# A change to a kernel

A Trainium2 kernel in raw Bass. Each change is traced through the code before it is run; then its result is given, and at the end why.

## The inputs

From the reference program:

~~~python
D_MODEL = 1024
BATCH = 1
SEQ = 512
DEPTH = 1
CHUNK = 64
N_PREV_CHUNKS = 8
BAND_CHUNKS = N_PREV_CHUNKS + 1
N_HEADS = 16
HEAD_DIM = 64
D_ATTN = N_HEADS * HEAD_DIM
D_CONV = D_MODEL
CONV_WIDTH = 3
MAX_REL = 256
D_FF = 4 * D_MODEL
N_BRANCHES = 2
EPS = 1e-6
NEG_INF = -1e30
DEPTH_2 = 2
F32 = jnp.float32
N_MIXERS = 4
GRID_W = 64
MEM_LEN = 256
NORM_EPS = 1e-6
ATT_HEADS = 16
ATT_KV_HEADS = 4
ATT_HEAD_DIM = D_MODEL // ATT_HEADS
ATT_Q_W = ATT_HEADS * ATT_HEAD_DIM
ATT_KV_W = ATT_KV_HEADS * ATT_HEAD_DIM
ROPE_THETA = 10000.0
WINDOW = 128
ATT_BLOCK = 128
NA_ROWS_MAX = 8
NA_COLS = 16
NA_QCOLS = 16
NA_KCOLS = NA_QCOLS + NA_COLS
X_HEADS = 4
X_HEAD_DIM = 128
X_W = X_HEADS * X_HEAD_DIM
HG_KEY_DIM = 128
HG_HEADS = D_MODEL // HG_KEY_DIM
HG_VAL_DIM = D_MODEL // HG_HEADS
HG_W = HG_HEADS * HG_KEY_DIM
HG_CHUNK = 16
SSM_INNER = 2 * D_MODEL
SSM_HEAD_DIM = 64
SSM_HEADS = SSM_INNER // SSM_HEAD_DIM
SSM_GROUPS = 8
SSM_HEADS_PER_GROUP = SSM_HEADS // SSM_GROUPS
def setup_inputs(seed=0):
    out = dict(first_inputs(seed))
    for name, value in second_inputs(seed + 1).items():
        if name != "x":
            out[name + "_2"] = value
    return out
def setup_inputs(seed=0):
    import zlib
    import numpy as np
    out = dict(_drawn_inputs(seed))
    spreads = {}
    factors = {'q_norm_g': 8.0,
     'k_norm_g': 8.0,
     'conv_b': 4.901,
     'b_gate': 8.0,
     'mem_norm_g_2': 4.602,
     'a_sink_2': 8.0,
     'b_lb_logits_2': 60.632,
     'ffn_conv_b_2': 4.283,
     'b_norm_g_2': 8.0}
    for name, (base, spread) in spreads.items():
        noise = np.random.default_rng([zlib.crc32(name.encode()), seed]).standard_normal(out[name].shape)
        drawn = base * np.exp(spread * noise) if base else spread * noise
        out[name] = jnp.asarray(drawn.astype(out[name].dtype))
    for name, factor in factors.items():
        out[name] = (out[name] * factor).astype(out[name].dtype)
    return out
~~~

## The kernel

This version passes the check below. Parts that the changes do not touch are left out, as marked.

~~~python
import itertools
from contextlib import ExitStack
import numpy as np
import concourse.bass as bass
from concourse import mybir
F32 = mybir.dt.float32
F32R = mybir.dt.float32r
ALU = mybir.AluOpType
ACT = mybir.ActivationFunctionType
P = 128
T = 512
D = 1024
DT = D // P
BLOCKS = T // P
# ... lines 15 to 19 left out
BANKS = 4
# ... lines 21 to 26 left out
MEM = 256
# ... lines 28 to 34 left out
PLACED = {"conv": [0, 1] * 12, "a_in": [1, 2, 3, 0, 6, 1, 2, 3, 0, 1, 2, 3, 0, 1, 0, 1],
          "memk0": [0, 1, 0, 1], "memv0": [0, 1], "memk1": [0, 1, 0, 1], "memv1": [0, 1], "last1": [4, 5, 6, 7]}
WIDE = {"up0": (6,), "ffn_in0": (4, 5, 6), "ffn_in1": (4, 5, 6), "a_out": (4,), "b_in": (6, 5), "b_out": (4,)}
# ... lines 38 to 74 left out
        self.slots = cbs * kt // SLOT_TILES
# ... lines 76 to 83 left out
def place_accumulators(stages, names):
    last, turn = {}, 0
    for name in names:
        st = stages[name]
        st.banks, st.before = [], []
        for c in range(MEM // P if name.startswith("memv") else st.cbs):
            extra = BANKS <= c < BANKS + len(WIDE.get(name, ()))
            if extra:
                bank = WIDE[name][c - BANKS]
            elif name in PLACED:
                bank = PLACED[name][c]
            else:
                bank = turn % BANKS
# ... lines 97 to 104 left out
    def wait(self):
        if self.last is not None:
            self.eng.wait_ge(*self.last)
    def __call__(self, ins, sem=None):
        sem = self.own if sem is None else sem
# ... lines 110 to 117 left out
        self.first, self.tiles, self.second = first, tiles, second
    def __getitem__(self, index):
        _, k, cols = index
        return self.first[:, k, cols] if k < self.tiles else self.second[:, k - self.tiles, cols]
class Unit:
    def __init__(self, q, k, width, bias, scale, sink, v, out_part, out_cols, last, dst, bank, blocks, at=0, heads_bias=None):
        self.q, self.k, self.width, self.bias, self.scale, self.sink = q, k, width, bias, scale, sink
        self.first = 3 * P - width if sink else 0
        self.v, self.out_part, self.out_cols, self.last, self.dst = v, out_part, out_cols, last, dst
        self.heads_bias, self.bank, self.at, self.blocks = heads_bias, bank, at, blocks
def build(nc, stream, x_in, mem_in, consts_in, rope_in, params_in, masks_in, ext_in, out):
    stages = {}
# ... lines 130 to 138 left out
    with ExitStack() as ctx:
        def sem(name):
            return ctx.enter_context(nc.semaphore(name))
        KB = 1024
# ... lines 143 to 148 left out
        x_res = sb("x_res", [DT, T], 48 * KB)
# ... lines 150 to 152 left out
        at = 96 * KB + -(-4 * CONST_W // 32) * 32
# ... lines 154 to 167 left out
        at = (at + 511) // 512 * 512
# ... lines 169 to 176 left out
        def ar(name, shape, kb, dtype=F32):
            return sb(name, shape, arena + int(kb * KB), dtype)
# ... lines 179 to 238 left out
        def const(name, n=P):
            c = CONST_COLS[name]
            return consts[:, c:c + n]
        def param(name, i=0):
            c = PARAM_COLS[name]
            return params[:, c + i:c + i + 1]
        acc = [ctx.enter_context(nc.psum_tensor(f"acc{i}", [P, T], F32)) for i in range(BANKS)]
        ps_s = [ctx.enter_context(nc.psum_tensor(f"ps_s{i}", [P, T], F32)) for i in range(2)]
        ps_t = ctx.enter_context(nc.psum_tensor("ps_t", [P, T], F32))
        ps_o = ctx.enter_context(nc.psum_tensor("ps_o", [P, T], F32))
# ... lines 249 to 261 left out
        split_made = sem("split_made")
# ... lines 263 to 265 left out
        place_accumulators(stages, [name for name, _, _ in STAGES if name not in TOKENS])
        banks = [*acc, *ps_s, ps_o, ps_t]
        SCORE_BANKS = [4, 5, 2, 3]
# ... lines 269 to 304 left out
        v_ready = sem("v_ready")
        rope_half = sem("rope_half")
        s_ready = sem("s_ready")
        s_used = sem("s_used")
        p_ready = sem("p_ready")
        pn_ready = sem("pn_ready")
        pt_made = sem("pt_made")
        pt_ready = sem("pt_ready")
# ... lines 313 to 318 stand in the diff
        last_pre = sem("last_pre")
        last_root = sem("last_root")
        last_rstd = sem("last_rstd")
        last_scaled = [sem(f"last_scaled{i}") for i in range(2)]
        last_turned = sem("last_turned")
        last_x = sem("last_x")
        eps_made = sem("eps_made")
# ... lines 326 to 353 left out
        for pair in range(HEADS // 2):
            for t, parity in itertools.product(range(BLOCKS), range(2)):
                h, off = 2 * pair + parity, HEAD_DIM * parity
                cols, last = slice(t * P, (t + 1) * P), parity == 1 and t == BLOCKS - 1
                units1.append(Unit(
# ... lines 359 to 362 left out
                    bank=SCORE_BANKS[2 * (t % 2) + parity], blocks=range(t + 1), heads_bias=(h, t == 0)))
# ... lines 364 to 366 left out
                units_win.append(Unit(
                    q=q_win[off:off + HEAD_DIM, pair, cols], k=k_win[off:off + HEAD_DIM, kv // 2, lo * P:hi * P],
                    width=(hi - lo) * P, bias=consts[:, m:m + (hi - lo) * P], scale=1.0, sink=(param("sink", h), small["neg_sink"][:, h:h + 1], h),
                    v=[v_win[:, b, kv * HEAD_DIM:(kv + 1) * HEAD_DIM] for b in range(lo, hi)],
                    out_part=off, out_cols=(t * P, (t + 1) * P), last=last, dst=o2[:, pair, :],
                    bank=SCORE_BANKS[2 * (t % 2) + parity], blocks=range(lo, hi)))
        for layer in range(2):
            for h in range(X_HEADS):
                for t in range(BLOCKS):
                    units_x[layer].append(Unit(
                        q=xq[:, h, t * P:(t + 1) * P], k=mem_k[layer][:, h, :], width=MEM, bias=small["zero"][:].to_broadcast([P, MEM]),
                        scale=float(P) ** -0.5, sink=None, v=[mem_v[layer][:, b, h * P:(h + 1) * P] for b in range(MEM // P)],
                        out_part=0, out_cols=(t * P, (t + 1) * P), last=t == BLOCKS - 1,
                        dst=o2[:, h + (0 if layer else DT), :], bank=SCORE_BANKS[t // 2], blocks=range(MEM // P), at=t % 2 * MEM))
# ... lines 381 to 394 left out
        after = lambda turn_: turn_ + (turn_ % TURN != TURN - 1)
# ... lines 396 to 401 left out
        TOKEN_BANKS = [0, 1, 2, 3, 4, 5, 6, 0, 1, 2, 3, 4, 5, 6, 0, 1, 2, 3, 4, 5, 7, 6, 0, 1]
        token_bank = [banks[i] for i in TOKEN_BANKS]
        def token_free(i):
            before = [j for j in range(i) if TOKEN_BANKS[j] == TOKEN_BANKS[i]]
            return (stages[TOKENS[before[-1] // BLOCKS]].free, before[-1] % BLOCKS + 1) if before else None
        def token_made(i):
            g, b = divmod(i, BLOCKS)
# ... lines 409 to 414 stand in the diff
        ACT_SLOTS = range(stages["b_in"].first_slot + 11, stages["b_out"].first_slot + 7)
        block = ctx.enter_context(nc.Block())
        @block.sync
        def _(sp):
            sp.dma_start(w_raw[:, 0, :], stream[0]).then_inc(loaded[0], 16)
            for i, part in enumerate(map(slice, X_CUTS[:-1], X_CUTS[1:])):
                sp.dma_start(x_res[:, part, :], x_in[:, part, :]).then_inc(x_loaded[i], 16)
            sp.dma_start(w_raw[:, 1, :], stream[1]).then_inc(loaded[1], 16)
            sp.dma_start(consts[:], consts_in).then_inc(small_in, 16)
            for s in range(2, RING):
                sp.dma_start(w_raw[:, s, :], stream[s]).then_inc(loaded[s], 16)
            sp.dma_start(masks_f32[:], masks_in).then_inc(masks_loaded, 16)
            with sp.Fori(1, n_slots // RING, 1) as it:
                for s in range(RING):
                    sp.wait_ge(slot_done, it * RING + (s + 1 - RING))
                    sp.dma_start(w_raw[:, s, :], stream[bass.ds(it * RING + s, 1)].rearrange("a p n -> p (a n)"))\
                        .then_inc(loaded[s], 16)
# ... lines 432 to 438 stand in the diff
        def _(pool):
            def split(slot):
                s = slot % RING
                pool.wait_ge(loaded[s], 16 * (slot // RING + 1))
                raw = w_raw[:, s, :]
                hi = w_hi[:, s, :, :].rearrange("p t n -> p (t n)")
                lo = w_lo[:, s, :, :].rearrange("p t n -> p (t n)")
                if slot in ACT_SLOTS:
                    hi_done, first = act_hi, 2 * (slot - ACT_SLOTS[0])
                else:
                    hi_done, first = hi_made, 2 * (slot - len(ACT_SLOTS) * (slot > ACT_SLOTS[0]))
                    for half in (slice(0, D // 2), slice(D // 2, D)):
                        nc.gpsimd.tensor_copy(hi[:, half], raw[:, half]).then_inc(hi_made, 1)
                parts = 2 if slot < 2 else 4
                for i in range(parts):
                    part = slice(i * D // parts, (i + 1) * D // parts)
# ... lines 455 to 461 left out
            for name, tiles in {"ffn_in0": 4 * DT, "b_in": 5 * DT, "ffn_in1": 6 * DT}.items():
                held[stages[name].first_slot + 4] = (h_ready, tiles + 2)
# ... lines 464 to 468 left out
        def _(pe):
# ... lines 470 to 480 left out
            def three_passes(st, ps, s, t, x_hi, x_lo, k, cols, done=1):
# ... lines 482 to 484 left out
                mm = nc.tensor.matmul(ps, lo, x_hi[:, k, 0:cols], start=False, stop=(k == st.kt - 1))
                if t == SLOT_TILES - 1 and done:
                    mm.then_inc(slot_done, done)
            def bank_free(st, c):
# ... lines 489 to 491 left out
                elif st.name == "conv":
                    pe.wait_ge(stages["v1"].free, c + 3)
                elif st.name == "gate":
                    pe.wait_ge(s_used, n["unit"])
                elif c == BANKS and st.name not in ("a_out", "b_out"):
                    pe.wait_ge(s_used, n["unit"])
                    out_free()
            def products(st, c, x_hi, x_lo, ready=None):
                bank_free(st, c)
                for k in range(st.kt):
# ... lines 502 to 506 left out
                    three_passes(st, banks[st.banks[c]][:], (st.first_slot + tile // SLOT_TILES) % RING,
                                 tile % SLOT_TILES, x_hi, x_lo, k, T)
            def lead_step(st, k, x_hi, x_lo, cols=T, done=1):
                for c in range(BANKS):
                    tile = k * BANKS + c
# ... lines 512 to 515 left out
                    three_passes(st, banks[st.banks[c]][:, 0:cols], (st.first_slot + tile // SLOT_TILES) % RING,
                                 tile % SLOT_TILES, x_hi, x_lo, k, cols, done)
            def lead_first(st, x_hi, x_lo, halves, ready):
# ... lines 519 to 521 left out
                for c in range(BANKS):
                    bank_free(st, c)
                    ps = banks[st.banks[c]][:]
# ... lines 525 to 527 left out
                for c in range(BANKS):
                    nc.tensor.matmul(banks[st.banks[c]][:], w_hi[:, s, c, :], x_lo[:, 0, :], start=False, stop=False)
# ... lines 530 to 559 left out
            def sum_square(i, tiles, ones, cols=T, sq=square):
# ... lines 561 to 564 left out
                nc.tensor.matmul(ps_t[:, 0:cols], ones, sq[:, n["sq"] % sq.shape[1], 0:cols],
                                 start=(i == 0), stop=(i == tiles - 1)).then_inc(sq_used, 1)
# ... lines 567 to 570 left out
            def summed_norm(cols=T):
# ... lines 572 to 575 left out
                nc.tensor.matmul(ps_t[:, 0:cols], const("ones"), rstd_in[:, 0:cols], start=True, stop=True).then_inc(x_summed, 1)
# ... lines 577 to 579 left out
            def transpose_v(st, c, src, blocks=BLOCKS):
# ... lines 581 to 583 left out
                for b in range(blocks):
                    mm = nc.tensor.transpose(ps_t[:, b * P:(b + 1) * P], src[:, b * P:(b + 1) * P], const("ident"))
                mm.then_inc(vt_done, 1)
            def scores(units, j):
# ... lines 588 to 593 left out
                for u in pair:
                    nc.tensor.matmul(banks[u.bank][:, u.at:u.at + u.width], u.q, u.k, start=True, stop=True).then_inc(s_ready, 1)
            def attention(units, p, p_t, also, begun=False):
                u0 = n["unit"]
                def turn_both(j):
                    take_t(pt_ready, u0 + 2 * j + 2)
                    pe.wait_ge(pn_ready, u0 + 2 * j + 2)
                    for i in range(2):
                        src = p[:, (u0 + 2 * j + i) % P_BUFS, units[2 * j].first:]
                        for b in range(2):
                            cols = slice((2 * i + b) * P, (2 * i + b + 1) * P)
                            mm = nc.tensor.transpose(ps_t[:, cols], src[:, b * P:(b + 1) * P], const("ident"))
                    mm.then_inc(pt_made, 2)
                def turn(i):
# ... lines 608 to 611 left out
                    for b in range(u.width // P):
                        mm = nc.tensor.transpose(ps_t[:, b * P:(b + 1) * P], src[:, b * P:(b + 1) * P], const("ident"))
                    mm.then_inc(pt_made, 1)
                def weigh(turn_):
# ... lines 616 to 625 left out
                    for at, (lane, b, i) in enumerate(order):
# ... lines 627 to 629 left out
                        mm = nc.tensor.matmul(
# ... lines 631 to 633 left out
                        if at >= len(order) - lanes:
                            mm.then_inc(pv_done, len(g))
# ... lines 636 to 658 left out
            def tokens(g, x_hi, x_lo, ready, then):
                st = stages[TOKENS[g]]
                for s in range(st.slots):
                    slot = st.first_slot + s
                    pe.wait_ge(split_made, slot + 1)
                    for b in range(BLOCKS):
# ... lines 665 to 669 left out
                        for half in range(2):
# ... lines 671 to 673 left out
                            hi, lo = (w[:, slot % RING, BANKS * half:BANKS * (half + 1), :].rearrange("p t n -> p (t n)")
# ... lines 675 to 678 left out
                            mm = nc.tensor.matmul(out_, x_hi[:, k, cols], lo, start=False, stop=(k == st.kt - 1))
                        if b == BLOCKS - 1:
                            mm.then_inc(slot_done, 1)
                        elif s == st.slots - 1:
                            mm.then_inc(tok_made, 1)
                        then(s * BLOCKS + b)
            def first_sums(at):
# ... lines 686 to 688 left out
                if at == 10:
                    take_t(rms_tok_made, 1)
                    pe.wait_ge(rms_ready, 1)
                    for b in range(BLOCKS):
                        mm = nc.tensor.transpose(ps_t[:, b * P:(b + 1) * P], rms[:, b * P:(b + 1) * P], const("ident"))
                    mm.then_inc(rms_turned, 1)
            def turn_tokens(g, at):
                if at in (2, 4, 6, 8):
# ... lines 697 to 700 left out
                    for c in range(BANKS):
                        cols = slice(c * P, (c + 1) * P)
                        mm = nc.tensor.transpose(ps_t[:, cols], qk_tok[:, i % 2, cols], const("ident"))
                    mm.then_inc(qk_turned, 1)
# ... lines 705 to 729 left out
            def square_sums(src, last):
                for b in range(BLOCKS):
                    mm = nc.tensor.matmul(ps_t[:, b:b + 1], src[:, b * P:(b + 1) * P], const("ones")[:, 0:1],
                                          start=False, stop=last and b == BLOCKS - 1)
                return mm
            def turning(st, count):
                bank_free(st, 0)
                for _ in range(count):
                    nc.tensor.matmul(banks[st.banks[0]][:, 0:P], const("ones"), const("ident"), start=True, stop=True)
            def last_block(st, x_hi, x_lo, sq, then):
                tiles = st.cbs * st.kt
                block_tiles(st, tiles - st.kt, tiles - 3, x_hi, x_lo)
# ... lines 742 to 745 left out
                nc.tensor.matmul(ps_t[:, 0:BLOCKS], const("ones"), small["zero"][:].to_broadcast([P, BLOCKS]), start=True, stop=False)
                square_sums(rstd_in, False)
                block_tiles(st, tiles - 3, tiles, x_hi, x_lo)
# ... lines 749 to 754 left out
                for b in range(BLOCKS):
                    mm = nc.tensor.matmul(ps_o[:, b * P:(b + 1) * P], rstd[:, b:b + 1].to_broadcast([P, P]), const("ident"),
                                          start=True, stop=True)
                mm.then_inc(y_rstd, 1)
                turning(then, 9)
                n["o"] += 1
            def last_slot(st, s, blocks):
                slot = st.first_slot + s
                pe.wait_ge(split_made, slot + 1)
                for b in blocks:
# ... lines 765 to 770 stand in the diff
                            pe.wait_ge(hid_ready, FF2 + k + 1)
                        hi, lo = (w[:, slot % RING, BANKS * half:BANKS * (half + 1), :].rearrange("p t n -> p (t n)") for w in (w_hi, w_lo))
                        out_ = banks[st.banks[b]][:]
                        nc.tensor.matmul(out_, hid_hi[:, k, cols], hi, start=(k == 0), stop=False)
                        nc.tensor.matmul(out_, hid_lo[:, k, cols], hi, start=False, stop=False)
                        mm = nc.tensor.matmul(out_, hid_hi[:, k, cols], lo, start=False, stop=(k == st.kt - 1))
                    if s == st.slots - 1 and (b < BLOCKS - 1 or st.name == "last1"):
                        mm.then_inc(last_made, 1)
                    elif b == BLOCKS - 1 and not (st.name == "last1" and s >= st.slots - LAST_SLOTS):
                        mm.then_inc(slot_done, 1)
            def last_turn(b):
                for half in range(2):
                    bank = banks[stages["last0"].banks[2 * (b % 2) + half]]
# ... lines 784 to 790 stand in the diff
                    mm.then_inc(last_turned, 1)
            def last_blocks():
# ... lines 793 to 805 stand in the diff
                lead(st, h_hi, h_lo, waits_for(h_ready, n["h"]), halves=4 + 2 * layer)
                block_at(st, BANKS, h_hi, h_lo)
                block_tiles(st, (BANKS + 1) * DT, (BANKS + 1) * DT + DT // 2, h_hi, h_lo)
                summed_norm()
                block_tiles(st, (BANKS + 1) * DT + DT // 2, (BANKS + 2) * DT, h_hi, h_lo)
                for c in range(BANKS + 2, st.cbs):
                    block_at(st, c, h_hi, h_lo)
                n["h"] += DT
# ... lines 814 to 823 left out
            def mixer_out(st, x_hi, then, first=BANKS):
# ... lines 825 to 828 left out
            def both_norms(k):
                early_norm(k)
                if k == 6:
# ... lines 832 to 835 left out
                    nc.tensor.matmul(ps_t[:, 0:MEM], const("ones"), mem_sq[:, 0, 0:MEM], start=True, stop=True)
                    for b in range(MEM // P):
                        mm = nc.tensor.matmul(ps_t[:, MEM + b:MEM + b + 1], mem_sq[:, 0, b * P:(b + 1) * P], const("ones")[:, 0:1],
                                              start=True, stop=True)
                    mm.then_inc(x_summed, 1)
            lead(st, h_hi, h_lo, waits_for(h_ready, n["h"]), both_norms)
            n["h"] += DT
            for c in range(BANKS, XQ_FIRST):
# ... lines 844 to 848 left out
            def mem_values(st, first, end):
                for i in range(first, end):
# ... lines 851 to 856 left out
                    hi, lo = (w[:, slot % RING, BANKS * (k % 2):BANKS * (k % 2 + 1), :].rearrange("p t n -> p (t n)") for w in (w_hi, w_lo))
                    out_, cols = banks[st.banks[b]][:], slice(b * P, (b + 1) * P)
                    nc.tensor.matmul(out_, mem_hi[:, k, cols], hi, start=(k == 0), stop=False)
                    nc.tensor.matmul(out_, mem_lo[:, k, cols], hi, start=False, stop=False)
                    mm = nc.tensor.matmul(out_, mem_hi[:, k, cols], lo, start=False, stop=(k == st.kt - 1))
                    if k % 2 and b == MEM // P - 1:
                        mm.then_inc(slot_done, 1)
            also = {i: [] for i in range(-2, len(units_win) + len(units_x[0]))}
            def side_step(name, i):
                if name == "a_in":
                    block_tiles(st, i, i + 1, h_hi, h_lo)
                elif name.startswith("memv"):
# ... lines 869 to 876 left out
            def mem_ready():
                pe.wait_ge(stages["a_in"].free, stages["a_in"].cbs)
                for name in ("memk0", "memv0"):
                    pe.wait_ge(stages[name].free, len(stages[name].banks))
# ... lines 881 to 893 left out
            lead_tiles = BANKS * st.kt
# ... lines 895 to 898 left out
            mixer_out(st, o_hi2, stages["ffn_in0"], BANKS + 1)
# ... lines 900 to 929 left out
            def head_scores(h, part):
                qd, grow = (hg_qd_f, hg_qd_b), (hg_grow_f, hg_grow_b)
                def own(d, bank):
                    for b in range(BLOCKS):
                        cols = slice(b * P, (b + 1) * P)
                        mm = nc.tensor.matmul(bank[:, cols], grow[d][:, cols], qd[d][:, cols], start=True, stop=True)
                    mm.then_inc(hg_st, 1)
                def level(i, bank):
                    for b in range(BLOCKS):
# ... lines 939 to 943 left out
                        mm = nc.tensor.matmul(bank[:, cols], hg_level_k[:, i, cols], q_, start=True, stop=True)
                    mm.then_inc(hg_st, 1)
# ... lines 946 to 962 left out
            def head_keys(h, d):
                take_t(hg_ke, 2 * h + d + 1)
                for b in range(BLOCKS):
                    mm = nc.tensor.transpose(ps_t[:, b * P:(b + 1) * P], hg_block_k[d][:, b * P:(b + 1) * P], const("ident"))
                mm.then_inc(hg_ket, 1)
            def head_updates(h, d):
                bank = ps_s[1 - d]
# ... lines 970 to 972 left out
                for b in range(BLOCKS - 1):
                    src = b + d
                    mm = nc.tensor.matmul(bank[:, b * P:(b + 1) * P], [hg_ke_f, hg_ke_b][d][:, src, :], hg_v[:, src, :],
                                          start=True, stop=True)
                mm.then_inc(hg_u, 1)
            def head_sum(h):
                take_t(hg_log, h + 1)
                pe.wait_ge(sq_ready, n["sq"] + 1)
                nc.tensor.matmul(ps_t[:], const("ones"), ffn_tmp[:, 0, :], start=True, stop=True).then_inc(sq_used, 1)
                n["sq"] += 1
            def head_out(h):
                pe.wait_ge(hg_chain, h + 1)
                out_free()
                for b in range(BLOCKS):
# ... lines 987 to 992 left out
                    for i, (left, right) in enumerate(parts):
                        mm = nc.tensor.matmul(ps_o[:, cols], left, right, start=(i == 0), stop=(i == len(parts) - 1))
                mm.then_inc(hg_o, 1)
# ... lines 996 to 1035 left out
        def _(act):
# ... lines 1037 to 1065 left out
            def x_half(i, gain, dst=None):
                nc.scalar.activation(h_hi[:, i, :] if dst is None else dst, x_res[:, i, :], ACT.Copy, scale=gain(i)).then_inc(x_hi_made, 1)
            def x_square(i, dst=None):
# ... lines 1069 to 1072 left out
                nc.scalar.activation(dst, x_res[:, i, :], ACT.Square).then_inc(x_sq, 1)
# ... lines 1074 to 1076 left out
            def attention(units, p, p_t, also, between=None):
# ... lines 1078 to 1092 left out
                def take(i):
# ... lines 1094 to 1097 left out
                    nc.scalar.activation(p_t[:, b, turned(i):turned(i) + u.width], ps_t[:, 0:u.width], ACT.Copy).then_inc(pt_ready, 1)
                def take_both(j):
# ... lines 1100 to 1103 left out
                    nc.scalar.activation(p_t[:, b:b + 2, turned(2 * j):turned(2 * j) + T // 2], ps_t[:].rearrange("p (u n) -> p u n", u=2), ACT.Copy).then_inc(pt_ready, 2)
# ... lines 1105 to 1117 left out
                def out_of(j):
                    if units[2 * j + 1].last:
                        act.wait_ge(pv_done, u0 + 2 * j + 2)
                        nc.scalar.activation(units[2 * j + 1].dst, ps_o[:], ACT.Copy).then_inc(o_copied, 1)
# ... lines 1122 to 1138 left out
            for part, (first, end) in enumerate(zip(X_CUTS[:-1], X_CUTS[1:])):
# ... lines 1140 to 1142 left out
                for i in range(first, end):
                    nc.scalar.activation(h_hi[:, i, :], x_res[:, i, :], ACT.Copy, scale=param("norm1_g", i)).then_inc(x_hi_made, 1)
# ... lines 1145 to 1159 left out
            def take_tokens(i):
                g, b = divmod(i, BLOCKS)
                act.wait_ge(qk_turned, i + 1)
                nc.scalar.activation(qk[:, BANKS * g:BANKS * (g + 1), b * P:(b + 1) * P], ps_t[:].rearrange("p (c n) -> p c n", n=P),
                                     ACT.Copy, scale=param("q_g") if g < 2 else small["k_g8"][:]).then_inc(qk_ready, 1)
# ... lines 1165 to 1195 left out
            for i in range(2 * HALF):
# ... lines 1197 to 1202 left out
                nc.scalar.activation(u_hi[:, i % HALF, :], t_, ACT.Copy).then_inc(u_hi_made, 1)
# ... lines 1204 to 1206 left out
            def gelus(layer):
                for i in range(FF2):
# ... lines 1209 to 1212 left out
                    nc.scalar.activation(hid_hi[:, i, :], t_, ACT.Copy).then_inc(hid_hi_made, 1)
# ... lines 1214 to 1247 left out
            def mem_halves(tiles):
                for i in tiles:
                    nc.scalar.activation(mem_hi[:, i, :], mem[:, i, :], ACT.Copy, scale=param("mem_g", i)).then_inc(x_hi_made, 1)
            def take_memory(layer):
                st_ = stages[f"memv{layer}"]
                act.wait_ge(slot_done, st_.first_slot + st_.slots)
# ... lines 1254 to 1296 left out
            def head_keys(h, d):
# ... lines 1298 to 1300 left out
                nc.scalar.activation([hg_ke_f, hg_ke_b][d][:].rearrange("p b n -> p (b n)"), ps_t[:], ACT.Copy).then_inc(hg_ke, 1)
# ... lines 1302 to 1317 left out
            def round_slot(h, at):
                slot = ACT_SLOTS[0] + 5 * h + at
                if slot in ACT_SLOTS:
# ... lines 1321 to 1323 left out
                    for half in (slice(0, D // 2), slice(D // 2, D)):
                        nc.scalar.activation(hi[:, half], w_raw[:, s, half], ACT.Copy).then_inc(act_hi, 1)
            def heads_hi(first, end):
                act.wait_ge(slot_done, st.first_slot + st.slots)
                for i in range(first, end):
                    act.wait_ge(hg_normed, i + 1)
                    nc.scalar.activation(o_hi3[:, X_HEADS + i, 0:T], o2[:, X_HEADS + i, :], ACT.Copy).then_inc(o_hi_made, 1)
# ... lines 1331 to 1334 left out
            for h in range(HG_HEADS):
# ... lines 1336 to 1351 left out
                elif h == HG_HEADS - 1:
# ... lines 1353 to 1356 left out
                nc.scalar.activation(hg_v[:].rearrange("p b n -> p (b n)"), ps_t[:], ACT.Copy).then_inc(v_ready, 1)
# ... lines 1358 to 1371 left out
            head_square(HG_HEADS - 1)
            head_root()
            post_norm(stages["b_out"])
            next_input(lambda i: param("norm_g", 48 + i))
            gelus(1)
            def last_square(half, b):
                bank = banks[stages[f"last{half}"].banks[b]][:]
# ... lines 1379 to 1391 stand in the diff
                act.wait_ge(last_made, BLOCKS + b)
                last_square(1, b)
                act.wait_ge(last_sum, BLOCKS + b + 1)
# ... lines 1395 to 1400 stand in the diff
        @block.vector
        def _(dve):
            step = Order(dve, dve_own)
            n = {"y": 0, "rms": 0, "v": 0, "unit": 0, "o": 0, "x": 0, "x_hi": DT}
            def split(src, hi, lo, sem_, gain=None):
                step.wait()
                if gain is None:
# ... lines 1408 to 1419 left out
            def layer_input(src, gain, cols=T, tiles=range(DT)):
                for i in tiles:
                    split(src[:, i, 0:cols], h_hi[:, i, 0:cols], h_lo[:, i, 0:cols], h_ready, gain(i))
            def x_rest(i, gain, dst=None, part=None):
# ... lines 1424 to 1426 left out
                step(nc.vector.scalar_tensor_tensor(h_lo[:, i, :] if dst is None else dst, x_res[:, i, :], gain(i),
                                                    f32(h_hi[:, i, :] if part is None else part), ALU.mult, ALU.subtract), h_ready)
            def x_sum(i):
# ... lines 1430 to 1435 left out
                else:
                    step(nc.vector.tensor_tensor(rstd_in[:], rstd_in[:], square[:, i % 2, :], ALU.add), done)
            def x_sums():
                for i in range(1, DT):
                    dve.wait_ge(x_sq, n["x"] + i + 1)
                    step.wait()
                    step(nc.vector.tensor_tensor(ps_t[:] if i < DT - 1 else rstd_in[:], ps_t[:], x_squares[:, i, :], ALU.add),
                         x_total if i == DT - 1 else None)
                n["x"] += DT
            def add_norm(gain, next_gain=None, summed=True):
# ... lines 1446 to 1451 left out
                def scaled_y(i):
                    step.wait()
                    step(nc.vector.scalar_tensor_tensor(ps_s[i % 2][:], y_all[:, i, :], gain(i), ps_o[:], ALU.mult, ALU.mult),
# ... lines 1455 to 1459 left out
                for i, after in zip(range(DT), [*range(1, DT), None]):
                    step.wait()
                    step(nc.vector.tensor_tensor(x_res[:, i, :], ps_s[i % 2][:], x_res[:, i, :], ALU.add), x_ready)
# ... lines 1463 to 1467 left out
            def take(st, c, dst):
                dve.wait_ge(slot_done, st.made(c))
                step.wait()
                step(nc.vector.tensor_copy(dst, banks[st.banks[c]][:]), st.free)
            def take_y(st, sq):
                for i in range(DT):
                    if i < DT - 1:
                        take(st, i, y_all[:, i, :])
                    if i >= 2:
                        dve.wait_ge(y_sq, DT * n["y"] + i)
                        step.wait()
                        step(nc.vector.tensor_tensor(ps_t[:] if i < DT - 1 else rstd_in[:], ps_t[:], sq[:, (i - 1) % 2, :], ALU.add), y_sq_used)
                dve.wait_ge(y_sq, DT * (n["y"] + 1))
                take(st, DT - 1, y_all[:, DT - 1, :])
            def scaled(st, c, dst, factor=None, rstd_of=rstd_in):
# ... lines 1483 to 1485 left out
                src, by = banks[st.banks[c]][:, 0:cols], rstd_of[:, 0:cols]
# ... lines 1487 to 1500 left out
            def attention(units, p, also):
                u0 = n["unit"]
                def top(i):
                    u, b = units[i], (u0 + i) % P_BUFS
                    dve.wait_ge(s_ready, u0 + i + 1 if units[i ^ 1].bank != u.bank else u0 + (i | 1) + 1)
# ... lines 1506 to 1641 left out
            def conv(c):
# ... lines 1643 to 1646 left out
                if part == 1:
# ... lines 1648 to 1650 left out
                    step(nc.vector.tensor_scalar(t_, u, w[2], param("conv_b", i), ALU.mult, ALU.add))
                    step.wait()
                    step(nc.vector.scalar_tensor_tensor(t_[:, 1:T], u[:, 0:T - 1], w[1], t_[:, 1:T], ALU.mult, ALU.add))
                    step.wait()
                    step(nc.vector.scalar_tensor_tensor(t_[:, 2:T], u[:, 0:T - 2], w[0], t_[:, 2:T], ALU.mult, ALU.add))
                elif part == 2:
# ... lines 1657 to 1672 left out
            for i in range(DT):
                for b in range(2):
# ... lines 1675 to 1677 left out
                    step(nc.vector.scalar_tensor_tensor(g, g, 1.0, banks[st.banks[2 * i + b]][:], ALU.add, ALU.mult), st.free)
                step.wait()
                step(nc.vector.tensor_tensor(gates[:, i, :], gates[:, i, :], gates[:, DT + i, :], ALU.add))
                split(gates[:, i, :], h_hi[:, i, :], h_lo[:, i, :], m_ready)
            st, gain = stages["out"], lambda i: param("norm2_g", i)
            for i in range(DT):
                dve.wait_ge(slot_done, st.made(i))
                step.wait()
                step(nc.vector.scalar_tensor_tensor(x_res[:, i, :], banks[st.banks[i]][:], 0.5, x_res[:, i, :], ALU.mult, ALU.add),
# ... lines 1687 to 1700 left out
            for half in range(2):
                st = stages[f"up{half}"]
                for i in range(HALF):
                    dve.wait_ge(slot_done, st.made(i))
                    step.wait()
                    step(nc.vector.scalar_tensor_tensor(u_tmp[:, i % 2, :], banks[st.banks[i]][:], 0.0, rstd_in[:], ALU.max, ALU.mult), st.free)
# ... lines 1707 to 1710 left out
                for i in range(DT):
                    dve.wait_ge(slot_done, st.made(i))
                    step.wait()
                    step(nc.vector.tensor_tensor(x_res[:, i, :], banks[st.banks[i]][:], x_res[:, i, :], ALU.add), st.free)
                    if half == 1:
                        x_rest(i, lambda i: param("norm_g", i))
                        x_sum(i)
            def conv_mlp(layer, next_gain, summed=True):
                invert_rms(rstd_in)
                st = stages[f"ffn_in{layer}"]
                def conv(i):
                    g, t_ = hid_tmp[:, i, :], ffn_tmp[:, i % 2, :]
                    w = [param("ffn_w", (3 * layer + k) * FF2 + i) for k in range(3)]
                    scaled(st, 2 * i, g)
                    step.wait()
                    step(nc.vector.tensor_scalar(t_, g, w[1], param("ffn_b", layer * FF2 + i), ALU.mult, ALU.add))
                    step.wait()
                    step(nc.vector.scalar_tensor_tensor(t_[:, 1:T], g[:, 0:T - 1], w[0], t_[:, 1:T], ALU.mult, ALU.add))
                    step.wait()
                    step(nc.vector.scalar_tensor_tensor(t_[:, 0:T - 1], g[:, 1:T], w[2], t_[:, 0:T - 1], ALU.mult, ALU.add),
# ... lines 1731 to 1742 left out
                    conv(i)
                    if i:
                        hidden_rest(i - 1)
                    hidden(i)
                hidden_rest(FF2 - 1)
                if layer == 0:
                    take_y(stages["ffn_out0"], ffn_tmp)
# ... lines 1750 to 1764 stand in the diff
                    dve.wait_ge(last_root, b + 1)
                    step.wait()
                    step(nc.vector.reciprocal(last_inv[:, b:b + 1], last_rms[:, b:b + 1]), last_rstd)
# ... lines 1768 to 1777 stand in the diff
                add_norm(lambda i: param("norm_g", 32 * layer + 8 + i), lambda i: param("norm_g", 32 * layer + 16 + i))
            def split_out(i, o_hi, taken=None):
                if taken is not None:
                    dve.wait_ge(o_copied, taken)
                split(o2[:, i, :], o_hi[:, i, 0:T], o_lo2[:, i, :], o_ready)
            for i in range(1, DT // 2):
                dve.wait_ge(x_sq, n["x"] + 2 * i + 2)
                step.wait()
                step(nc.vector.tensor_tensor(mem_sq[:, 0, :], mem_sq[:, 0, :], mem_sq[:, i, :], ALU.add))
            step.wait()
            step(nc.vector.tensor_tensor(mem_sq[:, 0, 0:MEM], mem_sq[:, 0, 0:MEM], mem_sq[:, 0, MEM:], ALU.add), x_total)
# ... lines 1789 to 1796 left out
            for c in range(XQ_FIRST):
                if c < 10:
                    dst, turned = q_win[:, c, :] if c < DT else k_win[:, c - DT, :], ps_s[c % 2][:]
                    dve.wait_ge(rope_half, 4 * (c + 1))
                    step.wait()
                    step(nc.vector.scalar_tensor_tensor(dst, banks[st.banks[c]][:], float(HEAD_DIM) ** -0.5 if c < DT else 1.0,
# ... lines 1803 to 1806 left out
                    step(nc.vector.tensor_tensor(dst, dst, turned, ALU.add), rope_ready)
                elif c < 12:
# ... lines 1809 to 1813 left out
            def mem_rest(i):
# ... lines 1815 to 1817 left out
                step(nc.vector.scalar_tensor_tensor(mem_lo[:, i, :], mem[:, i, :], param("mem_g", i), f32(mem_hi[:, i, :]),
# ... lines 1819 to 1825 left out
            for layer in range(2):
                for c in range(BANKS):
# ... lines 1828 to 1835 left out
            conv_mlp(0, lambda i: param("norm_g", 32 + i))
# ... lines 1837 to 1856 left out
            def head_states(h):
                for d, state in enumerate([hg_state_f, hg_state_b]):
                    dve.wait_ge(hg_u, 2 * h + d + 1)
                    blk = small_of("block", d)
                    u_ = ps_s[1 - d][:, 0:(BLOCKS - 1) * P].rearrange("p (b n) -> p b n", n=P)
                    for i in range(BLOCKS - 1):
# ... lines 1863 to 1866 left out
                        else:
                            over = b + d
                            step(nc.vector.scalar_tensor_tensor(state[:, b, :], state[:, b + 2 * d - 1, :], blk[:, over:over + 1],
                                                                u_[:, b, :], ALU.mult, ALU.add))
                step.wait()
                step(nc.vector.tensor_tensor(hg_ke_f[:], hg_s_f[:], hg_s_b[:], ALU.add), hg_chain)
# ... lines 1873 to 2030 left out
    half = HEAD_DIM // 2
# ... lines 2032 to 2051 left out
def layout(a):
# ... lines 2053 to 2060 left out
    cols = np.concatenate([np.arange(h * HEAD_DIM, (h + 1) * HEAD_DIM) for h in perm])
# ... lines 2062 to 2073 left out
    tiles = np.concatenate([np.asarray(o).reshape(-1, P, P) for o in order])
    at = 0
# ... lines 2076 to 2102 left out
~~~

## The check

Each version is built for the chip and then run in the instruction-level simulator with its race detector on. The run must end, and the outputs must be finite and agree with the reference within bounds. A version can fail by a data race, a semaphore race, a deadlock, NaN or inf, wrong values, a read of memory that it has not written, or a refusal by the build. The simulator fills memory that was never written with NaN and refuses most reads of bytes that still belong to an earlier tile. The race detector takes semaphore waits and drains, with what follows from them, as order. Queue order serves between TensorE's matmuls and transposes, except in the row-tile case below; on another engine it does not order a compute instruction's write after an earlier compute instruction's read, whatever the distance. It also counts as data races, when nothing orders them, two engines on one PSUM bank and 32-partition quadrant, reads included; two matmuls from different row tiles of one tiling mode into one bank and quadrant; and two Pool instructions in which different Q7 cores both read or both write the same 16 partitions, the cores being counted from each operand's start partition. A wait on an engine's compute instruction covers its earlier compute instructions. Most reads of SBUF or PSUM bytes last written under another tensor's name are refused, padding included.

## Change 1, to the kernel above

~~~diff
--- before.py
+++ after.py
@@ -313,6 +313,8 @@
         pv_done = sem("pv_done")
         o_taken = sem("o_taken")
         o_copied = sem("o_copied")
+        gain_turned = sem("gain_turned")
+        gain_made = sem("gain_made")
         last_made = sem("last_made")
         last_taken = sem("last_taken")
         last_sum = sem("last_sum")
@@ -409,6 +411,7 @@
             st = stages[TOKENS[g]]
             return (tok_made, (BLOCKS - 1) * g + b + 1) if b < BLOCKS - 1 else (slot_done, st.first_slot + st.slots)
         LAST_SLOTS = 4
+        gain_row = ar("gain_row", [2, T], 88)
         last_y = y_all[:, 0:BLOCKS, :]
         last_o = y_all[:, BLOCKS:2 * BLOCKS, :].rearrange("p (b h) n -> p b h n", b=2)
         last_sums, last_rms, last_inv = small["head_sums"], small["head_root"], small["head_inv"]
@@ -432,7 +435,7 @@
             for b in range(BLOCKS):
                 for first in (0, DT // 2):
                     cols, tiles = slice(b * P, (b + 1) * P), slice(first, first + DT // 2)
-                    sp.wait_ge(last_x, DT * b + first + DT // 2)
+                    sp.wait_ge(last_x, 2 * b + first // (DT // 2) + 1)
                     sp.dma_start(out[:, tiles, cols], x_res[:, tiles, cols]).then_inc(stored, 16)
             sp.wait_ge(stored, 16 * 2 * BLOCKS)
         @block.gpsimd
@@ -765,6 +768,8 @@
                     cols = slice(b * P, (b + 1) * P)
                     if s == 0 and st.name == "last0":
                         bank_free(st, b)
+                    elif s == 0:
+                        pe.wait_ge(gain_made, min(b, 1) + 1)
                     for half in range(2):
                         k = 2 * s + half
                         if b == 0 and st.name == "last0":
@@ -784,7 +789,7 @@
                     if b == 0:
                         pe.wait_ge(last_taken, BLOCKS)
                     elif b >= 2:
-                        pe.wait_ge(last_x, DT * (b - 2) + (half + 1) * DT // 2)
+                        pe.wait_ge(last_x, 2 * (b - 2) + half + 1)
                     pe.wait_ge(last_scaled[half], b + 1)
                     for i in range(DT // 2):
                         mm = nc.tensor.transpose(bank[:, i * P:(i + 1) * P], last_o[:, b % 2, half, i * P:(i + 1) * P], const("ident"))
@@ -793,13 +798,18 @@
                 first, st = stages["last0"], stages["last1"]
                 for s in range(first.slots):
                     last_slot(first, s, range(BLOCKS))
+                    if s in (1, 2):
+                        for i in range(BANKS):
+                            mm = nc.tensor.transpose(ps_s[s - 1][:, i * P:(i + 1) * P],
+                                                     param("norm_g", 56 + BANKS * (s - 1) + i).to_broadcast([P, P]), const("ident"))
+                        mm.then_inc(gain_turned, 1)
                 for s in range(st.slots - LAST_SLOTS):
                     last_slot(st, s, range(BLOCKS))
                 for b in range(BLOCKS):
                     for s in range(st.slots - LAST_SLOTS, st.slots):
+                        if b and s == st.slots - 1:
+                            last_turn(b - 1)
                         last_slot(st, s, [b])
-                    if b:
-                        last_turn(b - 1)
                 last_turn(BLOCKS - 1)
             def conv_mlp(layer):
                 st = stages[f"ffn_in{layer}"]
@@ -1379,13 +1389,15 @@
                 if BLOCKS * half + b >= 2:
                     act.wait_ge(last_sum, BLOCKS * half + b - 1)
                 nc.scalar.activation(ffn_tmp[:, b % 2, :], bank, ACT.Square, accum_out=last_sums[:, BLOCKS * half + b:BLOCKS * half + b + 1]).then_inc(last_sum, 1)
+            for half in range(2):
+                act.wait_ge(gain_turned, half + 1)
+                nc.scalar.activation(gain_row[:, half, :], ps_s[half][:], ACT.Copy).then_inc(gain_made, 1)
             for b in range(BLOCKS):
                 if b < BLOCKS - 1:
                     act.wait_ge(last_made, b + 1)
                 else:
                     act.wait_ge(slot_done, stages["last0"].first_slot + stages["last0"].slots)
                 last_square(0, b)
-                nc.scalar.activation(last_y[:, b, :], banks[stages["last0"].banks[b]][:], ACT.Copy).then_inc(last_taken, 1)
             nc.scalar.activation(small["root_warm"][:], small["eps_d"][:], ACT.Sqrt)
             act.wait_ge(last_pre, 1)
             for b in range(BLOCKS):
@@ -1395,6 +1407,8 @@
                 nc.scalar.activation(last_rms[:, b:b + 1], last_sums[:, BLOCKS + b:BLOCKS + b + 1], ACT.Sqrt, scale=1.0 / D,
                                      bias=last_rms[:, BLOCKS + b:BLOCKS + b + 1]).then_inc(last_root, 1)
                 act.wait_ge(last_rstd, b + 1)
+                if b == 0:
+                    act.wait_ge(last_taken, BLOCKS)
                 if b >= 2:
                     act.wait_ge(last_turned, 2 * (b - 2) + 1)
                 nc.scalar.activation(last_o[:, b % 2, 0, :], last_y[:, b, :], ACT.Copy, scale=last_inv[:, b:b + 1]).then_inc(last_scaled[0], 1)
@@ -1750,15 +1764,18 @@
                     add_norm(lambda i: param("norm_g", 24 + i), next_gain, summed)
             def last_add(b):
                 cols = slice(b * P, (b + 1) * P)
-                for i in range(DT):
-                    if i % (DT // 2) == 0:
-                        dve.wait_ge(last_turned, 2 * b + i // (DT // 2) + 1)
-                    bank, at = banks[stages["last0"].banks[2 * (b % 2) + i // (DT // 2)]], i % (DT // 2) * P
-                    step.wait()
-                    step(nc.vector.scalar_tensor_tensor(x_res[:, i, cols], bank[:, at:at + P], param("norm_g", 56 + i), x_res[:, i, cols],
-                                                        ALU.mult, ALU.add), last_x)
+                for half in range(2):
+                    tiles = slice(half * BANKS, (half + 1) * BANKS)
+                    dve.wait_ge(last_turned, 2 * b + half + 1)
+                    step.wait()
+                    step(nc.vector.tensor_tensor(x_res[:, tiles, cols], banks[stages["last0"].banks[2 * (b % 2) + half]][:].rearrange("p (i n) -> p i n", n=P),
+                                                 x_res[:, tiles, cols], ALU.add), last_x)
             def last_blocks():
-                dve.wait_ge(last_sum, BLOCKS)
+                dve.wait_ge(gain_made, 2)
+                for b in range(BLOCKS):
+                    dve.wait_ge(last_sum, b + 1)
+                    step.wait()
+                    step(nc.vector.tensor_tensor(last_y[:, b, :], banks[stages["last0"].banks[b]][:], gain_row[:, 0, :], ALU.mult), last_taken)
                 step.wait()
                 step(nc.vector.tensor_scalar(last_rms[:, BLOCKS:2 * BLOCKS], last_sums[:, 0:BLOCKS], 1.0 / D, EPS, ALU.mult, ALU.add), last_pre)
                 for b in range(BLOCKS):
@@ -1768,10 +1785,10 @@
                     if b >= 2:
                         dve.wait_ge(last_turned, 2 * (b - 2) + 2)
                     step.wait()
-                    step(nc.vector.tensor_scalar(last_o[:, b % 2, 1, :], banks[stages["last1"].banks[b]][:], last_inv[:, b:b + 1], None, ALU.mult),
-                         last_scaled[1])
-                    if b:
-                        last_add(b - 1)
+                    step(nc.vector.scalar_tensor_tensor(last_o[:, b % 2, 1, :], banks[stages["last1"].banks[b]][:], last_inv[:, b:b + 1],
+                                                        gain_row[:, 1, :], ALU.mult, ALU.mult), last_scaled[1])
+                    if b < BLOCKS - 1:
+                        last_add(b)
                 last_add(BLOCKS - 1)
             def mixer_out(layer):
                 take_y(stages["ab"[layer] + "_out"], square)
~~~

### Trace

1. Hunks in order.
   - Semaphores `gain_turned` and `gain_made` are new.
   - `gain_row`, [2, T] fp32, is new at arena + 88 KB, 4 KB per partition.
   - The SP store waits on `last_x` with 2 counts per block instead of 8.
   - In `last_slot`, last1 gains a `gain_made` wait at s == 0.
   - In `last_turn`, the `last_x` thresholds are rescaled.
   - PE adds eight gain transposes into `ps_s[0]` and `ps_s[1]`. `last_turn(b - 1)` moves before the last slot of block b.
   - ACT adds two gain copies and loses the `last_y` copies. It gains a `last_taken` wait at b == 0.
   - DVE's `last_add` becomes two wide adds. DVE now writes `last_y` times gain, and half 1 is scaled with `gain_row[:, 1, :]`. `last_add(b)` runs in its own iteration.

2. Gain layout. Does the transposed broadcast put gain on the right axis? `param("norm_g", 56 + BANKS * (s - 1) + i).to_broadcast([P, P])` is in[p, m] = g[p], so its transpose is out[m, n] = g[n] on every partition. At s=1, tiles 56..59 fill `ps_s[0]` columns 0..511. At s=2, tiles 60..63 fill `ps_s[1]`. The last banks hold tokens on partitions and 512 features on columns, so this is a row gain. The old add used `param("norm_g", 56 + i)` for i = 0..7, the same tiles. A broadcast operand already serves TensorE in `rstd[:, b:b + 1].to_broadcast([P, P])`.

3. Are `ps_s[0]` and `ps_s[1]` (banks 4 and 5) free at that point? WIDE gives ffn_in1 blocks c=4 and 5 to them, and c=6 to bank 6. Later blocks use `turn % BANKS`, banks 0..3. `conv(i)` reads blocks starting at 2i, so c=4 and 5 belong to hidden tile 2. Before the first transposes, `last_slot(first, 1, ...)` at b=0 has waited `hid_ready >= FF2 + k + 1` with k=3, so FF2+4, which is four layer-1 hidden tiles. The DVE chain uses `step.wait()`, so the reads of blocks 4 and 5 precede that count. The `add_norm` scratch in `ps_s` is older still. The bodies of `hidden` and `gelus` are partly left out; the printed lines show no scratch there in these banks, which are accumulators in the same stage.

4. `ps_s` after the copy. ACT waits `gain_turned >= 1`, copies bank 4, and raises `gain_made` to 1. It then does the same for bank 5 with 2. last1 uses banks 4, 5, 6, 7. At s=0, b=0 PE waits `min(0,1)+1` = 1 before writing bank 4. At b=1 it waits 2 before bank 5, and b=2, 3 also wait 2. Write-after-read is closed. ACT reads bank 4 while PE may write bank 5, which is another bank.

5. Can that wait deadlock? The gain copies follow `gelus(1)` on ACT, whose inputs come from ffn_in1 and DVE. Both sets of transposes are issued within last0, before any last1 wait. The copies depend on nothing later on PE. PE goes on.

6. `gain_row` bytes. ACT writes both halves under this name. DVE waits `gain_made >= 2` before its first read in `last_blocks`, and the half-1 reads come later on DVE. The arena placements of other tensors are left out, so overlap at 88..92 KB and the top of space cannot be formed.

7. last0 evacuation. ACT squares bank b and raises `last_sum` to b+1. DVE waits `last_sum >= b+1`, then reads the same bank into `last_y`. For b=0 that is 1, for b=3 it is 4. ACT meanwhile reads only bank b+1, so the two engines are never together on one bank. `ffn_tmp` reuse keeps its wait, `last_sum >= 1` at b=2. The old `dve.wait_ge(last_sum, BLOCKS)` protected `last_sums`; the b=3 wait has the same value before `last_pre`.

8. `last_y` hand-off. DVE raises `last_taken` to 4. ACT waits `last_taken >= 4` at b=0 before scaling `last_y[:, 0]`. PE waits the same 4 in `last_turn(0)` before overwriting last0's banks. Is the ACT Square read of those banks covered too? DVE observed `last_sum` up to 4 before finishing `last_taken`, so yes. `last_turn(1)` writes the other two banks later on PE, under the same wait.

9. Half 1. `scalar_tensor_tensor` has one PSUM tensor, one `[P, 1]` scalar and SBUF `gain_row`, with an SBUF output. One PSUM tensor input is legal on VectorE, as the Trainium skill's PSUM page allows at most one. `last_root >= b+1` follows ACT's `last_square(1, b)`, so the ACT read of that bank is over. Arithmetic is y · inv · g in both halves. The sums of squares are still taken before gain, so the rstd is unchanged.

10. Does the new order of PE and DVE close a cycle?
   - b=0: PE finishes last1 block 0. ACT computes the root, DVE the reciprocal and `last_scaled[1]` = 1, then DVE waits `last_turned >= 1` in `last_add(0)`. PE runs slots of block 1 up to the last and issues `last_turn(0)`, needing `last_taken` 4 and both `last_scaled` 1. All are met, so `last_turned` reaches 2.
   - b=1: PE finishes block 1's last slot, `last_made` reaches 6, and DVE moves on after `last_add(0)`. `last_turn(1)` comes in block 2.
   - b=2: DVE waits `last_turned >= 2` for `last_o` reuse, already reached. `last_turn(2)` sits in block 3 and waits `last_x >= 1`, then 2, from `last_add(0)`. DVE then gets `last_turned` 5 and 6.
   - b=3: DVE skips the add in the loop, then runs `last_add(3)`. PE's final `last_turn(3)` waits `last_x >= 3` and 4, from `last_add(1)`. No cycle.

11. `last_o` reuse. ACT at b=2 waits `last_turned >= 1`, half 0 of turn 0. DVE at b=2 waits 2. Those counts still rise by one per half on the printed `mm.then_inc(last_turned, 1)`.

12. `last_x` count. Two increments per block give 8 in total. SP waits `2*b + first // 4 + 1`: 1 and 2 at b=0, 7 and 8 at b=3. `last_add` half 0 covers tiles 0..3, matching the first store. Both operands of the wide add are [P, 4, 128]: a bank viewed with `(i n)`, and `x_res[:, tiles, cols]`. The two tile halves are disjoint, so a store of half 0 does not meet the add of half 1.

13. `last_taken` changes its incrementer from ACT to DVE via `step(..., last_taken)`. The old ACT increments are removed, so only one engine raises it. `Order` takes any semaphore; its count bookkeeping is partly left out, but `last_pre` and `last_x` go through it the same way.

14. Weighing. No certain fault appears. The riskiest new access is the PE write into `ps_s[0]` and `ps_s[1]` during last0, closed before by `pe.wait_ge(hid_ready, FF2 + k + 1)` and after by `pe.wait_ge(gain_made, min(b, 1) + 1)`. The unseen remainder is what else occupies arena + 88 KB. The forecast is a pass.

Verdict before the run: it passes the check (chance of passing: 81 in 100).

### Result

The version passed the check.

## Why change 1 passed

A near version failed with a data race:

~~~text
PsumBankConflict: PSUM bank conflict (core 0): PE WRITE(ps_s0) and the earlier Activation READ(ps_s0) both use PSUM bank 4, partitions 0-31, and nothing orders them: the earlier instruction is Activation instruction #1018 and engine PE is only synchronized with Activation instructions through #1017.
Prior Instruction I-18547 : ACT Activation wait:S[gain_turned]>=1 out=[dt.float32@gain_row_156_set:[[1024, 128], [1, 512]]] in=[dt.float32@ps_s0_set:[[512, 128], [1, 512]], 0, 1, 0] func=ActivationFunctionType.Copy  update:S[gain_made]++1
[cut]
~~~

From that version to this one:

~~~diff
--- before.py
+++ after.py
@@ -769,4 +769,6 @@
                     if s == 0 and st.name == "last0":
                         bank_free(st, b)
+                    elif s == 0:
+                        pe.wait_ge(gain_made, min(b, 1) + 1)
                     for half in range(2):
                         k = 2 * s + half
~~~

The place most easily broken is the borrowed pair `ps_s[0]` and `ps_s[1]`. During last0, PE transposes the gains into banks 4 and 5 and ACT copies them to `gain_row`. last1 then accumulates in the same banks, since `"last1": [4, 5, 6, 7]`.

The added `pe.wait_ge(gain_made, min(b, 1) + 1)` holds last1's first slot. Block 0 needs 1, the copy of bank 4. Block 1 needs 2, the copy of bank 5.

The near version lacks only that wait. Its message names the ACT Copy that waits for `gain_turned>=1` and raises `gain_made`, against `PE WRITE(ps_s0)`. PE was synchronized with Activation only through #1017, and the copy is #1018. The PE instruction is not named; it is likely last1's first matmul into bank 4. `gain_turned` orders PE before ACT, and without the new line nothing printed orders that copy before last1's write. A clash on bank 5 in that version is not run.

The deciding rule comes from the message and the Trainium skill's PSUM page: two engines' accesses to one bank and 32-partition quadrant must be ordered. The skill reports a hardware error and wrong data for such collisions.

The trace in hindsight. The forecast was right. Step 4 decided it: thresholds 1, 2, 2, 2 cover banks 4 and 5 before last1 writes them.

Step 7 is false in "ACT meanwhile reads only bank b+1": DVE does not hold ACT back, so ACT may be on any later last0 bank. The pair stays apart because ACT has finished bank b.

Step 10 is false in "`last_made` reaches 6": last0 raises it for blocks 0 to 2 only, so last1's block 1 makes it 5, which matches ACT's `BLOCKS + b` at b = 1.

Steps 3, 6 and 13 leaned on left-out lines: users of `ps_s`, arena placement and `Order`. The pass settles those doubts for the simulator only.

To carry over. When a change borrows a PSUM bank for a short value that another engine copies out, check that the next PE writer of that bank is ordered after the copy, for instance by a wait on the copy's own semaphore or on a later compute instruction of that engine, with a threshold that covers each borrowed bank.
